# A change to a kernel

A Trainium2 kernel in raw Bass. Each change is traced through the code before it is run; then its result is given, and at the end why.

## The inputs

From the reference program:

~~~python
D_MODEL = 1024
BATCH = 1
SEQ = 256
DEPTH = 4
CHUNK = 64
N_MIXERS = 3
ALPHA = (2.0 * DEPTH) ** 0.25
BETA = (8.0 * DEPTH) ** -0.25
LN_EPS = 1e-5
RMS_EPS = 1e-5
N_SSD_LAYERS = (DEPTH + 2) // 3
N_SWA_LAYERS = (DEPTH + 1) // 3
N_CA_LAYERS = DEPTH // 3
SSD_D_INNER = 2 * D_MODEL
SSD_HEAD_DIM = 64
SSD_N_HEADS = SSD_D_INNER // SSD_HEAD_DIM
SSD_N_GROUPS = 4
SSD_HEADS_PER_GROUP = SSD_N_HEADS // SSD_N_GROUPS
SSD_D_STATE = 128
SSD_CONV = 4
SSD_CONV_DIM = SSD_D_INNER + 2 * SSD_N_GROUPS * SSD_D_STATE
SSD_IN_DIM = SSD_D_INNER + SSD_CONV_DIM + SSD_N_HEADS
SWA_N_HEADS = 16
SWA_N_KV_HEADS = 4
SWA_HEAD_DIM = D_MODEL // SWA_N_HEADS
SWA_GROUP = SWA_N_HEADS // SWA_N_KV_HEADS
SWA_WINDOW = 128
SWA_BAND_CHUNKS = SWA_WINDOW // CHUNK
SWA_IN_DIM = (SWA_N_HEADS + 2 * SWA_N_KV_HEADS) * SWA_HEAD_DIM
CA_N_HEADS = 16
CA_HEAD_DIM = D_MODEL // CA_N_HEADS
CA_PREV_CHUNKS = 8
CA_BAND = (CA_PREV_CHUNKS + 1) * CHUNK
CA_REL_CLIP = 128
MOE_N_EXPERTS = 16
~~~

The reference program's inputs, by name, type and shape:

~~~text
x: float32 [1, 256, 1024]
ssd_w_in: float32 [2, 1024, 5152]
ssd_conv_w: float32 [2, 4, 3072]
ssd_conv_b: float32 [2, 3072]
ssd_dt_bias: float32 [2, 32]
ssd_a_log: float32 [2, 32]
ssd_d_skip: float32 [2, 32]
ssd_norm_w: float32 [2, 2048]
ssd_w_out: float32 [2, 2048, 1024]
swa_w_in: float32 [1, 1024, 1536]
swa_sinks: float32 [1, 16]
swa_w_out: float32 [1, 1024, 1024]
ca_w_in: float32 [1, 1024, 3072]
ca_rel_bias: float32 [1, 16, 192]
ca_w_out: float32 [1, 1024, 1024]
router_w: float32 [1024, 16]
router_bias: float32 [16]
moe_w_gate: float32 [4, 16, 1024, 256]
moe_w_up: float32 [4, 16, 1024, 256]
moe_w_down: float32 [4, 16, 256, 1024]
ln_mix_g: float32 [4, 1024]
ln_mix_b: float32 [4, 1024]
ln_ffn_g: float32 [4, 1024]
ln_ffn_b: float32 [4, 1024]
~~~

## The kernel

This version passes the check below. Parts that the changes do not touch are left out, as marked.

~~~python
from contextlib import ExitStack
import concourse.bass as bass
from concourse import mybir
F32 = mybir.dt.float32
BF16 = mybir.dt.bfloat16
F32R = mybir.dt.float32r
I32 = mybir.dt.int32
ALU = mybir.AluOpType
ACT = mybir.ActivationFunctionType
AX = mybir.AxisListType
P = 128
D = 1024
T = 256
TT = T // P
KT = D // P
DEPTH = 4
CH = 64
ALPHA = (2.0 * DEPTH) ** 0.25
# ... lines 19 to 25 stand in the diff
CT_X = DI // P
CT_BC = XBC // P
CONV = 4
AH = 16
DH = 64
KVH = 4
REL_CLIP = 128
N_REL = CH - 1 + REL_CLIP + 1
NEG = -1.0e30
NE = 16
FF = D // 4
# ... lines 37 to 42 stand in the diff
PEEL = 2
CAP = CH
# ... lines 45 to 51 stand in the diff
N_IN = {SSD: (DI + XBC) // 256, SWA: 6, CA: 12}
N_OUT = {SSD: 8, SWA: 4, CA: 4}
UNIT0 = []
PROJ0 = []
_u = _p = 0
for _k in KINDS:
    UNIT0.append(_u)
    PROJ0.append(_p)
    _u += N_IN[_k] + N_OUT[_k]
    _p += N_IN[_k]
N_UNITS = _u
def trunk(nc, a, out):
    ctx = ExitStack()
    with ctx:
        def sb(name, shape, dt=F32):
            return ctx.enter_context(nc.sbuf_tensor(name, shape, dt))
        def sem(name):
            return ctx.enter_context(nc.semaphore(name))
        ring = sb("ring", [P, RING, UW])
        x = sb("x", [P, TT, D])
        ln_gb = sb("ln_gb", [P, 2, D])
# ... lines 73 to 77 left out
        d_rows = sb("d_rows", [CT_X, 2, 2])
# ... lines 79 to 87 left out
        rs = sb("rs", [P, TT])
        iota_c = sb("iota_c", [P, 2 * CAP])
        ident_r = sb("ident_r", [P, P], F32R)
        pick = sb("pick", [2 * NH, NH], F32R)
        ones_r = sb("ones_r", [P, P], F32R)
        triu_r = sb("triu_r", [P, P], F32R)
# ... lines 94 to 102 stand in the diff
            return moe_ctx.enter_context(nc.sbuf_tensor(name, shape, dt))
        slot_tok = mb("slot_tok", [P, NE, T], BF16)
        x_hi = mb("x_hi", [P, TT, D], F32R)
        x_lo = mb("x_lo", [P, TT, D], F32R)
        w_hi = [mb(f"{n}_hi", [P, UW], F32R) for n in ("gate", "up")]
        w_lo = [mb(f"{n}_lo", [P, UW], F32R) for n in ("gate", "up")]
# ... lines 109 to 123 left out
        y_hi = mb("y_hi", [P, 2, D], F32R)
        y_lo = mb("y_lo", [P, 2, D], F32R)
        moe_ctx.close()
        top = [0]
        def take(n, reset=None):
# ... lines 129 to 131 left out
            assert top[0] <= ARENA
# ... lines 133 to 136 left out
        sz = take(CT_X * T).rearrange("p (c t) -> p c t", t=T)
        xdt = take(TT * DI).rearrange("p (a c) -> p a c", a=TT)
        cbm = take(NG * SC).rearrange("p (g c) -> p g c", g=NG)
        seg = take(HB * SC).rearrange("p (g c) -> p g c", g=HB)
        dec = take(HB * SC).rearrange("p (g c) -> p g c", g=HB)
        mm_ = take(HB * SC).rearrange("p (g c) -> p g c", g=HB)
        dts = take(8 * TT * NH).rearrange("p (n c) -> p n c", n=8)
        par_rows = xdt[:, 0, 0:4 * P].rearrange("p (j n c) -> p j n c", j=2, n=2)
        gsum = take(NG * T, 0).rearrange("p (g t) -> p g t", g=NG)
# ... lines 146 to 150 left out
        v = take(TT * D).rearrange("p (a c) -> p a c", a=TT)
        oT = take(8 * T).rearrange("p (c t) -> p c t", t=T)
# ... lines 153 to 156 left out
        revx = take(384)
        rel = take(N_REL)
        ps = [ctx.enter_context(nc.psum_tensor(f"ps{i}", [P, 512], F32)) for i in range(8)]
        rev_dram = nc.dram_tensor("rev_dram", (AH, CH, 384), F32, kind="Internal").ap()
        loaded = [sem(f"loaded{s}") for s in range(RING)]
# ... lines 162 to 168 stand in the diff
            "dt_ps", "dt_abs", "dt_exp", "dt_u", "dt_ln", "dt_sb", "cum_ps", "cum_sb", "conv_acc", "conv_done",
            "cb_ps", "cb_sb", "xs_ps", "xdt_sb", "bc_ps", "seg_sb", "dec_sb", "m_sb", "y_ps", "y2_sb", "sq_sb",
            "ss_ps", "ss_sb", "ss_root", "yn_sb",
            "bias_sb", "rel_in", "rev_sb", "rev_out", "bias_in0", "bias_in1", "s_ps", "max_sb", "exp_sb", "p_sb", "pt_ps", "pt_sb", "o_ps", "o_sb",
            "rt_ps", "rt_exp", "gates_sb", "store", "pool_step")}
# ... lines 174 to 176 left out
            return par[:, j, 96 + t:97 + t]
        def par_cb(j, tile):
            return par[:, j, 96 + 32 + tile:97 + 32 + tile]
        def par_nw(j, t):
            return par[:, j, 96 + 64 + t:97 + 64 + t]
# ... lines 182 to 194 stand in the diff
        def landed(u):
            return sum(slot(n) == slot(u) for n in range(u + 1))
        def landed_moe(gw, o, e, n):
            return (gw * NE + o) * (16 * UPE // RING) + 16 * ((e * UPE + n) // RING + 1)
        def down_half(t, half):
            return t.rearrange("p (f n) -> p f n", f=FT)[:, :, half * 512:half * 512 + 512]
        lo_sems = (("gate_lo", 2), ("up_lo", 2), ("down_lo", 2))
        block = ctx.enter_context(nc.Block())
        @block.sync
        def _(sp):
            def put(u, src, g):
                L = max(n for n in range(DEPTH) if UNIT0[n] <= u)
                n = u - UNIT0[L]
# ... lines 208 to 212 left out
                dst = ring[:, slot(u), :].rearrange("p (a b) -> p a b", a=src.shape[1])
                if u == 1:
                    sp.wait_ge(S["x_in"], 16)
                sp.dma_start(dst, src).then_inc(loaded[slot(u)], 16)
# ... lines 217 to 231 left out
            for L in range(DEPTH):
                kind = KINDS[L]
                u = UNIT0[L]
                if kind == SSD:
                    j = occ[L]
                    for n, (what, i) in enumerate(order):
# ... lines 238 to 240 left out
                elif kind == SWA:
                    for n in range(N_IN[SWA]):
                        put(u + n, w_in_unit(a["swa_w_in"][0], 256 * n), g)
                    wo = a["swa_w_out"][0]
                else:
                    for n in range(N_IN[CA]):
                        put(u + n, w_in_unit(a["ca_w_in"][0], 256 * n), g)
                    wo = a["ca_w_out"][0]
                u += N_IN[kind]
                for n in range(N_OUT[kind]):
# ... lines 251 to 256 left out
                last = UNIT0[L] + N_IN[kind] + N_OUT[kind]
                views = (gate_v, up_v, down_v)
                def expert(gw, o, e, n):
                    k = e * UPE + n
                    if k < RING:
                        sp.wait_ge(*used(max(u for u in range(last - RING, last) if slot(u) == k)))
                    name, per = lo_sems[n]
                    sp.wait_ge(S[name], (gw * NE + o + (E0 + e - RING // UPE + 1)) * per)
                    dst = ring[:, k % RING, :]
# ... lines 266 to 285 left out
                sp.wait_ge(S["nwin_sb"], L + 1)
# ... lines 287 to 295 left out
        def _(pe):
            def unit_wait(u):
                pe.wait_ge(loaded[slot(u)], 16 * landed(u))
            def unit(u, r):
                return ring[:, slot(u), :].rearrange("p (a b) -> p a b", a=r)
            def turn_x(n):
# ... lines 302 to 306 left out
                for kp in range(4):
                    for k in (2 * kp, 2 * kp + 1):
                        for tt in range(TT):
                            c = (k % 2) * T + tt * P
                            t = pe.transpose(ps[kp][:, c:c + P], x[:, tt, k:D:KT], ident[:])
                    t.then_inc(S["xt_ps"], 1)
            def project_in(u, pg):
                unit_wait(u)
                if pg >= 4:
                    pe.wait_ge(S["proj_free"], pg - 3)
                w = unit(u, KT)
                for c in range(2):
                    for k in range(KT):
# ... lines 320 to 338 stand in the diff
                pe.wait_ge(S["par_rows_d"], 2)
                for j in range(2):
                    pe.transpose(ps[7][:, 176 * j:176 * j + 96], par_rows[0:96, j, 0, :], ident[0:96, 0:96])
                    t = pe.transpose(ps[7][:, 176 * j + 96:176 * j + 176], par_rows[0:80, j, 1, :], ident[0:80, 0:80])
                t.then_inc(S["par_ps"], 1)
# ... lines 344 to 346 left out
            def xt_wait(n):
                pe.wait_ge(S["xt_sb"], 4 * (n + 1))
            def ssd(L):
                j = occ[L]
                pg0 = PROJ0[L]
                u0 = UNIT0[L]
# ... lines 353 to 361 left out
                for n in range(4):
                    project_in(u0 + n, pg0 + n).then_inc(S["proj_ready"], 1)
# ... lines 364 to 373 left out
                for n in range(4, 12):
                    project_in(u0 + n, pg0 + n).then_inc(S["proj_ready"], 1)
                pe.wait_ge(S["conv_done"], j * CT_BC + 8)
                pe.wait_ge(S["cum_sb"], 2 * (j + 1))
                for g in range(NG):
                    bt, c_t = cv[:, CT_X + g, :], cv[:, CT_X + NG + g, :]
# ... lines 380 to 382 left out
                for n in range(12, 20):
                    project_in(u0 + n, pg0 + n).then_inc(S["proj_ready"], 1)
                pe.wait_ge(S["conv_done"], j * CT_BC + 24)
                for q in range(8):
                    tt, c4 = q % 2, q // 2
                    if q < 4:
                        pe.wait_ge(S["cb_sb"], NG * j + q + 1)
# ... lines 390 to 394 left out
                def bc(h):
                    if h == 0:
                        pe.wait_ge(S["proj_free"], pg0 + 20)
# ... lines 398 to 401 left out
                def yh(h):
# ... lines 403 to 405 left out
                    if h % 4 == 0 and h >= 16:
                        pe.wait_ge(S["y2_sb"], j * CT_X + 2 * (h // 4 - 3))
# ... lines 408 to 411 left out
                    pe.matmul(o[:, c:c + T], xdt[:, 0, h * DH:h * DH + DH], mm_[:, h % HB, 0:T], start=True, stop=False)
                    t = pe.matmul(o[:, c + P:c + T], xdt[:, 1, h * DH:h * DH + DH], mm_[:, h % HB, T:SC],
                                  start=False, stop=True)
                    t.then_inc(S["y_ps"], 1)
                def sumsq(g):
                    if g >= 1:
                        pe.wait_ge(S["ss_sb"], j * NG + g)
                    for c in range(4):
                        pe.wait_ge(S["sq_sb"], j * CT_X + 4 * g + c + 1)
# ... lines 421 to 428 left out
                    yh(h)
                    if h % 8 == 4 and h >= 8:
                        sumsq(h // 8 - 1)
                def ready(ct):
                    if ct == 0:
# ... lines 434 to 441 stand in the diff
                pg0, u0 = PROJ0[L], UNIT0[L]
                xt_wait(2 * L)
                nqk = 5 if kind == SWA else 8
                for n in range(nqk):
                    project_in(u0 + n, pg0 + n).then_inc(S["proj_ready"], 1)
                for n in range(nqk, N_IN[kind]):
                    pg = pg0 + n
                    unit_wait(u0 + n)
                    pe.wait_ge(S["proj_free"], pg - 3)
                    w = unit(u0 + n, KT)
# ... lines 452 to 455 left out
                    t.then_inc(S["proj_ready"], 1)
                pe.wait_ge(S["proj_free"], pg0 + N_IN[kind])
# ... lines 458 to 488 left out
                scores(0)
                scores(1)
                for h in range(AH):
                    turn_p(h)
                    if h + 2 < AH:
# ... lines 494 to 500 stand in the diff
                    for k in range(KT):
                        t = pe.matmul(ps[4][:, tt * NE:tt * NE + NE], xT[:, k, tt * P:tt * P + P], w_rt[:, k, :],
                                      start=k == 0, stop=k == KT - 1)
                t.then_inc(S["rt_ps"], 1)
                if L == 0:
                    pe.wait_ge(S["zeroed"], 6)
# ... lines 507 to 511 left out
                pe.matmul(ps[5][:, 2 * NE:3 * NE], ones_r[:, :], chosen[:, 1, :], start=False, stop=True)\
                    .then_inc(S["pos_ps"], 1)
                pe.wait_ge(S["nwin_sb"], L + 1)
# ... lines 515 to 518 left out
                pe.wait_ge(S["xlo_sb"], L + 1)
                def gather(bank, kp, pair):
                    for k in (2 * kp, 2 * kp + 1):
                        o = ps[bank][:, (k % 2) * T:(k % 2) * T + T].rearrange("p (e m c) -> p e m c", e=PAIR, m=2)
                        for part, src in enumerate((x_hi, x_lo)):
                            for tt in range(TT):
                                t = pe.matmul(o[:, :, part, :], src[:, tt, k:D:KT], disp[:, tt, pair, 0:CAP],
                                              start=tt == 0, stop=tt == TT - 1)
                    t.then_inc(S["fill_ps"], 1)
                def gate_up(gw, o, e):
                    E = gw * NE + o + (E0 + e)
                    pe.wait_ge(S["fill_sb"], gw * FILLS + o * 2 + (3 + 4 * (e // PAIR)))
                    pe.wait_ge(S["htl_sb"], E)
                    for n, (hi_ready, lo_ready, done) in enumerate((("gate_hi", "gate_lo", "gate_used"),
                                                                    ("up_hi", "up_lo", "up_used"))):
                        for k in range(KT):
# ... lines 535 to 537 left out
                            if n == 0 and k == KT - 2:
                                pe.wait_ge(S["fill_sb"], gw * FILLS + o * 2 + (4 + 4 * (e // PAIR)))
                            for m, w in enumerate((w_hi[n], w_lo[n])):
# ... lines 541 to 551 left out
                def down(gw, o, e):
# ... lines 553 to 555 left out
                    for half in range(2):
                        pe.wait_ge(S["down_hi"], 2 * E + half + 1)
                        pe.wait_ge(S["down_lo"], 2 * E + half + 1)
                        for f in range(FT):
                            for m, w in enumerate((w_hi[2], w_lo[2])):
                                c = f * D + half * 512
                                t = pe.matmul(ps[1 + half][:, :], hi_lo_h[:, f, :, :].rearrange("p m c -> p (m c)"), w[:, c:c + 512],
                                              start=f == 0 and m == 0, stop=f == FT - 1 and m == 1)
                        t.then_inc(S["yp_ps"], 1)
                def combine(gw, o, e):
                    E = gw * NE + o + (E0 + e)
                    pe.wait_ge(S["sel_tok"], E + 1)
                    for half in range(2):
                        pe.wait_ge(S["ylo_sb"], 2 * E + half + 1)
                        for tt in range(TT):
                            for y in (y_hi, y_lo):
                                t = pe.matmul(ps[4 + 2 * tt + half][:, :], sel[:, e % 2, tt * P:tt * P + P],
                                              y[:, e % 2, half * 512:half * 512 + 512], start=False, stop=False,
                                              skip_group_check=True)
                    t.then_inc(S["comb_ps"], 1)
                def slots(gw):
                    pe.wait_ge(S["gates_hl"], L + 1)
                    pe.wait_ge(S["disp_sb"], gw * 2 + 2)
# ... lines 579 to 582 left out
                    t.then_inc(S["gates_ps"], 1)
                    for q in range(NE // 2):
                        if q >= 3:
                            pe.wait_ge(S["tok_v" if (q - 3) % 2 else "tok_a"], gw * 4 + ((q - 3) // 2 + 1))
                        elif q == 2:
                            pe.wait_ge(S["gs_sb"], gw + 1)
# ... lines 589 to 592 left out
                        t.then_inc(S["pro_ps"], 1)
                    pe.wait_ge(S["tok_a"], gw * 4 + 4)
                    pe.wait_ge(S["tok_v"], gw * 4 + 4)
                def step(gw, o, e):
# ... lines 597 to 602 left out
                    for r in range(2):
                        if e < NE - PAIR:
                            n = 2 * (e % PAIR) + r
                            pair = bass.ds(o + (e // PAIR + 1) * PAIR, PAIR)
                            pe.wait_ge(S["fill_sb"], gw * FILLS + o * 2 + (4 + 4 * (e // PAIR) + n))
# ... lines 608 to 613 left out
                with pe.Fori(g, g1) as gw:
                    pe.wait_ge(S["disp_sb"], gw * 2 + 1)
                    for kp in range(4):
                        gather(kp, kp, slice(0, PAIR))
# ... lines 618 to 631 left out
            for L in range(DEPTH):
                if KINDS[L] == SSD:
# ... lines 634 to 641 left out
        def _(act):
# ... lines 643 to 654 left out
                act.dma_start(par_rows[64:80, j, 1, :], a["ssd_norm_w"][j].rearrange("(c p) -> c p", p=P)).then_inc(S["par_in"], 16)
            act.dma_start(d_rows[:, :, :], a["ssd_d_skip"].rearrange("j (c r) -> c j r", r=2)).then_inc(S["par_in"], 16)
            act.dma_start(a_row[0:1, :, :], a["ssd_a_log"].rearrange("(o j) h -> o j h", o=1)).then_inc(S["par_in"], 16)
            def xt_evac(n):
                for kp in range(4):
# ... lines 660 to 665 stand in the diff
                    act.activation(rs[:, tt:tt + 1], mv[:, tt, 1:2], ACT.Sqrt).then_inc(S["ln_root"], 1)
            def ssd(L):
                j = occ[L]
                pg0 = PROJ0[L]
                def silu_conv(n):
# ... lines 671 to 683 left out
                for n in range(12):
                    act.wait_ge(S["proj_ready"], pg0 + n + 1)
# ... lines 686 to 688 left out
                    act.activation(xbc[:, s:s + 2, 3:259], ps[(pg0 + n) % 4][:, :].rearrange("p (a t) -> p a t", a=2),
                                   ACT.Copy).then_inc(S["proj_free"], 1)
                    if n >= 1:
                        silu_conv(n - 1)
                silu_conv(11)
                for n in range(12, 20):
                    act.wait_ge(S["proj_ready"], pg0 + n + 1)
# ... lines 696 to 701 stand in the diff
                        act.wait_ge(S["m_sb"], j * NH + h - HB + 1)
                    act.activation(dec[:, h % HB, :], seg[:, h % HB, :], ACT.Exp).then_inc(S["dec_sb"], 1)
                    if h % 4 == 2 and h >= 4:
                        square(j, h // 4 - 1)
                for g in range(NG - 1):
# ... lines 707 to 712 stand in the diff
            def square(j, q):
                for c in (2 * q, 2 * q + 1):
                    act.wait_ge(S["y2_sb"], j * CT_X + c + 1)
                    if c >= 4:
                        act.wait_ge(S["ss_ps"], j * NG + c // 4)
                    act.activation(sq[:, c % 4, :], sz[:, c, :], ACT.Square).then_inc(S["sq_sb"], 1)
            def attention(L):
                m = att[L]
                kind = KINDS[L]
                pg0 = PROJ0[L]
                scale = float(DH) ** -0.5
                for n in range(4):
                    act.wait_ge(S["proj_ready"], pg0 + n + 1)
                    act.activation(qT[:, 2 * n:2 * n + 2, :], ps[(pg0 + n) % 4][:, :].rearrange("p (a t) -> p a t", a=2),
                                   ACT.Copy, scale=scale).then_inc(S["proj_free"], 1)
                if kind == SWA:
                    act.wait_ge(S["proj_ready"], pg0 + 5)
                    bank = ps[(pg0 + 4) % 4]
                    for g in range(KVH):
                        src = bank[DH * (g % 2):DH * (g % 2) + DH, (g // 2) * T:(g // 2) * T + T]
                        for half in range(2):
                            ins = act.activation(kT[DH * half:DH * half + DH, g, :], src, ACT.Copy)
                            if g == KVH - 1 and half == 1:
                                ins.then_inc(S["proj_free"], 1)
                    nv = 5
                else:
                    for n in range(4, 8):
                        act.wait_ge(S["proj_ready"], pg0 + n + 1)
                        act.activation(kT[:, 2 * n - 8:2 * n - 6, :],
                                       ps[(pg0 + n) % 4][:, :].rearrange("p (a t) -> p a t", a=2),
                                       ACT.Copy).then_inc(S["proj_free"], 1)
                    nv = 8
                for n in range(nv, N_IN[kind]):
                    act.wait_ge(S["proj_ready"], pg0 + n + 1)
# ... lines 747 to 752 stand in the diff
                    act.activation(lg[:, b, 0:P], lg[:, b, 0:P], ACT.Exp, bias=hst[:, b, 0:1],
                                   accum_out=hst[:, b, 2:3])
                    if kind == SWA:
                        act.activation(hst[:, b, 4:6], hst[:, b, 0:2], ACT.Exp, bias=sinks[:, h:h + 1])
                    act.activation(lg[:, b, P:SC], lg[:, b, P:SC], ACT.Exp, bias=hst[:, b, 1:2],
                                   accum_out=hst[:, b, 3:4]).then_inc(S["exp_sb"], 1)
                    act.wait_ge(S["pt_ps"], AH * m + h + 1)
                    if h >= 2:
                        act.wait_ge(S["o_ps"], AH * m + h - 1)
                    act.activation(pT[:, b, :], ps[2 + b][:, 0:SC], ACT.Copy).then_inc(S["pt_sb"], 1)
                    if h % 4 == 3:
                        act.wait_ge(S["o_ps"], AH * m + h + 1)
# ... lines 765 to 770 stand in the diff
                    c = slice(s * UW // 2, (s + 1) * UW // 2)
                    act.wait_ge(S["gate_used"], (gw * NE + o) * 2 + (2 * (E0 + e) + s - 1))
                    act.activation(w_hi[0][:, c], ring[:, e * UPE % RING, c], ACT.Copy).then_inc(S["gate_hi"], 1)
            def down_high(gw, o, e, half):
                act.wait_ge(loaded_moe[(e * UPE + 2) % RING], landed_moe(gw, o, e, 2))
                act.wait_ge(S["yp_ps"], (gw * NE + o) * 2 + (2 * (E0 + e) + half - 1))
                act.activation(down_half(w_hi[2][:, :], half), down_half(ring[:, (e * UPE + 2) % RING, :], half), ACT.Copy)\
                    .then_inc(S["down_hi"], 1)
            def moe(L, g):
                act.activation(x_hi[:, :, :], x[:, :, :], ACT.Copy).then_inc(S["xhi_sb"], 1)
# ... lines 781 to 783 left out
                act.wait_ge(S["nwin_sb"], L + 1)
                g1 = act.snap(g + act.value_load(nwin[0:1, 0:1], min_val=1, max_val=T // CAP))
                def fill_evac(gw, o, n, buf, kp, bank):
                    act.wait_ge(S["fill_ps"], gw * FILLS + o * 2 + (n + 1))
                    act.activation(xg[:, buf, 2 * kp:2 * kp + 2, :, :].rearrange("p k e c -> p (k e c)"),
                                   ps[bank][:, :], ACT.Copy).then_inc(S["fill_sb"], 1)
                def step(gw, o, e):
# ... lines 791 to 793 left out
                    if e < NE:
                        act.wait_ge(S["up_used"], 2 * E + 2)
                        act.activation(fold[:, :], ps[0][CAP:P, :], ACT.Copy).then_inc(S["fold_sb"], 1)
                    if e == 0:
                        for q in range(0, NE // 2, 2):
                            act.wait_ge(S["pro_ps"], gw * (NE // 2) + (q + 1))
                            act.activation(slot_tok[:, 2 * q:2 * q + 2, :],
                                           ps[SLOT_BANKS[q % 3]][:, :].rearrange("p (e t) -> p e t", e=2), ACT.Copy)\
                                .then_inc(S["tok_a"], 1)
                    if 1 <= e <= NE:
                        act.wait_ge(S["comb_ps"], E - 2)
                        if e == 1:
                            act.wait_ge(S["tok_a"], gw * 4 + 4)
                            act.wait_ge(S["tok_v"], gw * 4 + 4)
                        act.activation(sel[:, (e - 1) % 2, :].unsqueeze(1), slot_tok[:, bass.ds(o + (e - 1), 1), :], ACT.Copy)\
                            .then_inc(S["sel_tok"], 1)
                    for half in range(2):
                        if 1 <= e <= NE:
                            c = slice(half * 512, half * 512 + 512)
                            act.wait_ge(S["yp_ps"], 2 * E + (half - 1))
                            act.activation(y_hi[:, (e - 1) % 2, c], ps[1 + half][:, :], ACT.Copy).then_inc(S["yhi_sb"], 1)
                        if half == 0 and e < NE:
                            act.wait_ge(S["sum_sb"], E + 1)
                            act.activation(sil[:, :], gu[:, 0:FF], ACT.Silu).then_inc(S["sil_sb"], 1)
                    for r in range(2):
# ... lines 819 to 822 left out
                        if r == 0 and e < NE:
                            act.wait_ge(S["ht_ps"], E + 1)
                            act.activation(hi_lo_h[:, :, 0, :], ps[0][:, 0:FT * CAP].rearrange("p (f c) -> p f c", f=FT),
                                           ACT.Copy).then_inc(S["hth_sb"], 1)
# ... lines 827 to 847 left out
            for L in range(DEPTH):
                if KINDS[L] == SSD:
# ... lines 850 to 860 left out
        def _(dve):
# ... lines 862 to 867 left out
            for to, of in ((ident_r, ident[:, :]), (ones_r, ones[:, :]), (triu_r, triu[:, 0:P])):
                dve.tensor_copy(to[:, :], of).then_inc(S["zeroed"], 1)
            for n in range(2):
                dve.tensor_copy(pick[n * NH:n * NH + NH, :], ident[0:NH, 0:NH]).then_inc(S["zeroed"], 1)
            dve.memset(zero[:, :].bitcast(F32), 0.0).then_inc(S["zeroed"], 1)
            dve.wait_ge(S["par_in"], 16 * 8)
            dve.wait_ge(S["pool_step"], 1)
            for j in range(2):
                dve.tensor_copy(par_rows[0:CT_X, j, 1, :].rearrange("c (r q) -> c r q", r=2),
                                d_rows[:, j, :].unsqueeze(2).to_broadcast([CT_X, 2, DH])).then_inc(S["par_rows_d"], 1)
            dve.wait_ge(S["par_ps"], 1)
# ... lines 879 to 884 stand in the diff
                for tt in range(TT):
                    for half in range(2):
                        c = slice(half * 512, half * 512 + 512)
                        dve.scalar_tensor_tensor(x[:, tt, c], x[:, tt, c], ALPHA, ps[4 + 2 * tt + half][:, :],
                                                 ALU.mult, ALU.add).then_inc(S["res_done"], 1)
                for tt in range(TT):
                    for half in range(2):
                        c = slice(half * 512, half * 512 + 512)
                        dve.wait_ge(S["res_done"], 4 * n + 2 * tt + half + 1)
                        ins = dve.bn_stats(st[:, tt, half, :], x[:, tt, c])
# ... lines 895 to 897 left out
                dve.wait_ge(S["lngb_in"], 32 * (n + 1))
                for tt in range(TT):
                    dve.wait_ge(S["ln_root"], TT * n + tt + 1)
                    dve.reciprocal(rs[:, tt:tt + 1], rs[:, tt:tt + 1]).then_inc(S["ln_rs"], 1)
                    link(dve.scalar_tensor_tensor(x[:, tt, :], x[:, tt, :], mv[:, tt, 0:1], ln_gb[:, 0, :],
                                                  ALU.subtract, ALU.mult))
# ... lines 904 to 906 left out
            def ssd(L):
# ... lines 908 to 917 left out
                link(dve.scalar_tensor_tensor(dts[:, 7, :], dts[:, 4, :], 1.0, dts[:, 2, :], ALU.subtract, ALU.subtract))
                link(dve.reciprocal(dts[:, 2, :], dts[:, 4, :]))
                link(dve.tensor_tensor(dts[:, 7, :], dts[:, 7, :], dts[:, 2, :], ALU.mult))
                link(dve.tensor_tensor(dts[:, 6, :], dts[:, 6, :], dts[:, 7, :], ALU.subtract))
# ... lines 922 to 928 left out
                def conv(n):
                    dve.wait_ge(S["proj_free"], PROJ0[L] + n + 1)
# ... lines 931 to 953 left out
                for lo_c, hi_c, src in ((0, T, 0), (T, SC, P)):
                    ins = dve.tensor_tensor(acT[NH:2 * NH, lo_c:hi_c], ps[6][0:NH, src:T], acT[NH:2 * NH, lo_c:hi_c].bitcast(F32),
                                            ALU.subtract)
# ... lines 957 to 959 left out
                for g in range(NG):
                    dve.wait_ge(S["cb_ps"], NG * j + g + 1)
# ... lines 962 to 971 left out
                def gating(c):
# ... lines 973 to 975 left out
                    dve.tensor_tensor(sz[:, c, :], ytmp[:, c % 2, :], sz[:, c, :], ALU.mult).then_inc(S["y2_sb"], 1)
                def mean_square(g):
                    dve.wait_ge(S["ss_ps"], NG * j + g + 1)
                    dve.tensor_scalar(gsum[:, g, :], ps[3][:, (g % 2) * T:(g % 2) * T + T], 1.0 / (DI // NG), EPS,
                                      ALU.mult, ALU.add).then_inc(S["ss_sb"], 1)
                def group_norm(g):
                    dve.wait_ge(S["ss_root"], NG * j + g + 1)
                    link(dve.reciprocal(gsum[:, g, :], gsum[:, g, :]))
# ... lines 984 to 989 stand in the diff
                    dve.wait_ge(S["bc_ps"], j * NH + h + 1)
                    if h >= HB:
                        dve.wait_ge(S["dec_sb"], j * NH + h - HB + 1)
                    dve.tensor_scalar(seg[:, h % HB, 0:T], ps[h % 3][:, 0:T], acs[:, 0, h:h + 1], 0.0,
                                      ALU.subtract, ALU.min).then_inc(S["seg_sb"], 1)
                    dve.tensor_scalar(seg[:, h % HB, T:SC], ps[h % 3][:, T:SC], acs[:, 1, h:h + 1], 0.0,
                                      ALU.subtract, ALU.min).then_inc(S["seg_sb"], 1)
                    if h % 4 == 1 and h >= 4:
                        gating(2 * (h // 4) - 2)
                        gating(2 * (h // 4) - 1)
                    if h in (15, 23, 31):
                        mean_square(h // 8 - 1)
# ... lines 1002 to 1010 stand in the diff
                if kind == CA:
                    dve.wait_ge(S["rel_in"], 16)
                    dve.tensor_copy(revx[0:AH, 0:127], rel[0:AH, N_REL - 1:N_REL].to_broadcast([AH, 127]))
                    dve.tensor_copy(revx[0:AH, 127:127 + N_REL], rel[0:AH, ::-1])
                    dve.tensor_copy(revx[0:AH, 127 + N_REL:384], rel[0:AH, 0:1].to_broadcast([AH, 384 - 127 - N_REL]))\
                        .then_inc(S["rev_sb"], 1)
                for h in range(AH):
# ... lines 1018 to 1036 left out
                    else:
                        dve.tensor_scalar(hst[:, b, 0:2], hst[:, b, 6:8], -1.0, None, ALU.mult).then_inc(S["max_sb"], 1)
                    dve.wait_ge(S["exp_sb"], AH * m + h + 1)
                    if kind == SWA:
                        link(dve.tensor_tensor(hst[:, b, 2:4], hst[:, b, 2:4], hst[:, b, 4:6], ALU.add))
                    link(dve.reciprocal(hst[:, b, 8:10], hst[:, b, 2:4]))
# ... lines 1043 to 1048 stand in the diff
                    dve.wait_ge(S[("gate_hi", "up_hi")[n]], (gw * NE + o) * 2 + (2 * (E0 + e) + s + 1))
                    dve.tensor_tensor(w_lo[n][:, c], ring[:, (e * UPE + n) % RING, c], w_hi[n][:, c].bitcast(F32),
                                      ALU.subtract).then_inc(S[("gate_lo", "up_lo")[n]], 1)
            def up_high(gw, o, e):
                dve.wait_ge(loaded_moe[(e * UPE + 1) % RING], landed_moe(gw, o, e, 1))
                for s in range(2):
                    c = slice(s * UW // 2, (s + 1) * UW // 2)
                    dve.wait_ge(S["up_used"], (gw * NE + o) * 2 + (2 * (E0 + e) + s - 1))
                    dve.tensor_copy(w_hi[1][:, c], ring[:, (e * UPE + 1) % RING, c]).then_inc(S["up_hi"], 1)
            def moe(L, g):
# ... lines 1059 to 1063 left out
                dve.wait_ge(S["xhi_sb"], L + 1)
                dve.tensor_tensor(x_lo[:, :, :], x[:, :, :], x_hi[:, :, :].bitcast(F32), ALU.subtract).then_inc(S["xlo_sb"], 1)
# ... lines 1066 to 1086 left out
                link(dve.tensor_scalar(small(11, 4), best, 1.0, -NEG, ALU.subtract, ALU.mult))
# ... lines 1088 to 1100 left out
                dve.tensor_tensor(gates[:, :, :, 1], R(0), gates[:, :, :, 0].bitcast(F32), ALU.subtract).then_inc(S["gates_hl"], 1)
                dve.wait_ge(S["pos_ps"], L + 1)
# ... lines 1103 to 1105 left out
                dve.tensor_scalar(posm[:, :, :], posm[:, :, :], -1.0, None, ALU.add).then_inc(S["posm_sb"], 1)
# ... lines 1107 to 1110 left out
                dve.tensor_copy(nwin[0:1, 0:1], m1[0:1, 13:14]).then_inc(S["nwin_sb"], 1)
                dve.wait_ge(S["nwin_sb"], L + 1)
                dve.wait_ge(S["posm_sb"], L + 1)
                g1 = dve.snap(g + dve.value_load(nwin[0:1, 0:1], min_val=1, max_val=T // CAP))
                def y_low(gw, o, e, half):
                    E = gw * NE + o + (E0 + e)
                    c = slice(half * 512, half * 512 + 512)
                    dve.wait_ge(S["yhi_sb"], 2 * E + half + 1)
                    dve.tensor_tensor(y_lo[:, e % 2, c], ps[1 + half][:, :], y_hi[:, e % 2, c].bitcast(F32), ALU.subtract)\
                        .then_inc(S["ylo_sb"], 1)
                def step(gw, o, e):
# ... lines 1122 to 1127 left out
                    if e == 0:
                        dve.wait_ge(S["gates_ps"], gw + 1)
                        dve.tensor_reduce(gate_slot[:, :], ps[1][:, 0:2 * NE].rearrange("p (e m) -> p e m", m=2), AX.X, ALU.add)\
                            .then_inc(S["gs_sb"], 1)
                        for q in range(1, NE // 2, 2):
                            dve.wait_ge(S["pro_ps"], gw * (NE // 2) + (q + 1))
                            dve.tensor_copy(slot_tok[:, 2 * q:2 * q + 2, :],
                                            ps[SLOT_BANKS[q % 3]][:, :].rearrange("p (e t) -> p e t", e=2)).then_inc(S["tok_v"], 1)
                        dve.wait_ge(S["gs_sb"], gw + 1)
# ... lines 1137 to 1146 left out
                    if e < NE:
                        dve.wait_ge(S["hth_sb"], E + 1)
                        dve.tensor_tensor(hi_lo_h[:, :, 1, :], ps[0][:, 0:FT * CAP].rearrange("p (f c) -> p f c", f=FT),
                                          hi_lo_h[:, :, 0, :].bitcast(F32), ALU.subtract).then_inc(S["htl_sb"], 1)
                    if e + 1 < NE:
                        low(gw, o, e + 1, 1)
                def one_hot_slots(experts):
                    n = experts.stop - experts.start
                    dve.tensor_tensor(disp[:, :, experts, :],
                                      posm[:, :, experts].unsqueeze(3).to_broadcast([P, TT, n, 2 * CAP]),
                                      iota_c[:, :].unsqueeze(1).unsqueeze(1).to_broadcast([P, TT, n, 2 * CAP]), ALU.is_equal)\
                        .then_inc(S["disp_sb"], 1)
                with dve.Fori(g, g1) as gw:
                    dve.wait_ge(S["comb_ps"], gw * NE + E0)
                    one_hot_slots(slice(0, PAIR))
                    one_hot_slots(slice(PAIR, NE))
# ... lines 1163 to 1166 left out
                    dve.wait_ge(S["disp_sb"], gw * 2 + 2)
                    dve.tensor_scalar(posm[:, :, :], posm[:, :, :], -float(CAP), None, ALU.add).then_inc(S["win_done"], 1)
                    dve.wait_ge(S["win_done"], gw + 1)
# ... lines 1170 to 1179 left out
                dve.nop().then_inc(S[name], E0 * n)
            dve.nop().then_inc(S["h_sb"], E0 - 1)
            g = 0
            for L in range(DEPTH):
                if KINDS[L] == SSD:
# ... lines 1185 to 1191 stand in the diff
                norm(2 * L + 1)
        @block.gpsimd
        def _(pool):
            pool.dma_start(x[:], a["x"][0].rearrange("(t p) d -> p t d", p=P)).then_inc(S["x_in"], 16)
            pool.dma_start(w_rt[:, :, :], a["router_w"].rearrange("(p k) e -> p k e", k=KT)).then_inc(S["rt_in"], 16)
# ... lines 1197 to 1209 left out
            def gains(n):
# ... lines 1211 to 1213 left out
                for i, w in enumerate((g, b)):
                    pool.dma_start(ln_gb[:, i, :], a[w][n // 2:n // 2 + 1, :].to_broadcast([P, D])).then_inc(S["lngb_in"], 16)
            def ssd(L):
                j = occ[L]
                for h in range(NH):
                    pool.wait_ge(S["dec_sb"], j * NH + h + 1)
                    pool.wait_ge(S["cb_sb"], NG * (j + 1))
                    if h >= HB:
                        pool.wait_ge(S["y_ps"], j * NH + h - HB + 1)
                    pool.tensor_tensor(mm_[:, h % HB, :], dec[:, h % HB, :], cbm[:, h // HPG, :], ALU.mult)\
                        .then_inc(S["m_sb"], 1)
            def mask(rows, b, cols, at):
                pool.memset(bias[rows, b, cols], NEG).then_inc(S["bias_sb"], 1)
                pool.wait_ge(S["bias_sb"], at)
            def swa():
# ... lines 1229 to 1236 left out
                mask(slice(0, CH), 0, slice(CH, P), 1)
                mask(slice(0, CH), 0, slice(P + 3 * CH, SC), 2)
                mask(slice(0, P), 0, slice(P, P + CH), 3)
                mask(slice(CH, P), 0, slice(P + CH, P + 2 * CH), 4)
            def ca():
                pool.wait_ge(S["ln_done"], TT * 4)
                pool.dma_start(rel[0:AH, :], a["ca_rel_bias"][0]).then_inc(S["rel_in"], 16)
                for b in range(2):
                    mask(slice(0, CH), b, slice(CH, P), 5 + 2 * b)
                    mask(slice(0, CH), b, slice(P + 3 * CH, SC), 6 + 2 * b)
                pool.wait_ge(S["rev_sb"], 1)
                pool.dma_start(rev_dram, revx[0:AH, :].unsqueeze(1).to_broadcast([AH, CH, 384])).then_inc(S["rev_out"], 16)
            def moe(L, g):
                pool.wait_ge(S["nwin_sb"], L + 1)
                g1 = pool.snap(g + pool.value_load(nwin[0:1, 0:1], min_val=1, max_val=T // CAP))
                with pool.Fori(g, g1) as gw:
                    with pool.Fori(0, NE // BODY) as i:
                        for b in range(BODY):
                            for half in range(2):
                                pool.wait_ge(S["down_hi"], (gw * NE + i * BODY) * 2 + (2 * (E0 + b) + half + 1))
                                w, hi, lo = (down_half(t, half)
                                             for t in (ring[:, (b * UPE + 2) % RING, :], w_hi[2][:, :], w_lo[2][:, :]))
                                pool.tensor_tensor(lo, w, hi.bitcast(F32), ALU.subtract).then_inc(S["down_lo"], 1)
# ... lines 1260 to 1263 left out
            for L in range(DEPTH):
                if KINDS[L] == SSD:
                    ssd(L)
                elif KINDS[L] == SWA:
# ... lines 1268 to 1277 left out
def kernel(**inputs):
# ... lines 1279 to 1288 left out
    out = nc.dram_tensor("out", (T, D), _mybir.dt.float32, kind="ExternalOutput").ap()
    trunk(nc, aps, out)
    r = _run(nc, [arrays], core_ids=[0])
    return r.results[0]["out"].reshape(1, T, D)
~~~

## The check

Each version is built for the chip and then run in the instruction-level simulator with its race detector on. The run must end, and the outputs must be finite and agree with the reference within bounds. A version can fail by a data race, a semaphore race, a deadlock, NaN or inf, wrong values, a read of memory that it has not written, or a refusal by the build. The simulator fills memory that was never written with NaN and refuses most reads of bytes that still belong to an earlier tile.

## Change 1, to the kernel above

~~~diff
--- before.py
+++ after.py
@@ -19,7 +19,7 @@
 EPS = 1e-5
 DI = 2 * D
 NH = 32
-HB = 4
+HB = 3
 NG = 4
 HPG = NH // NG
 XBC = DI + 2 * NG * 128
@@ -37,6 +37,7 @@
 FT = FF // P
 UW = 2048
 RING = 6
+LB = 4
 UPE = 3
 BODY = 4
 SLOT_BANKS = (2, 3, 1)
@@ -45,7 +46,7 @@
 PAIR = 2
 E0 = 2
 FILLS = 4 * NE // PAIR
-ARENA = 26400
+ARENA = 24900
 SC = P + T
 SSD, SWA, CA = 0, 1, 2
 KINDS = [i % 3 for i in range(DEPTH)]
@@ -94,9 +95,13 @@
         zero = sb("zero", [1, 512], F32R)
         nwin = sb("nwin", [1, 1], I32)
         mix_ctx = ExitStack()
+        with nc.sbuf_tensor("lhs_parts", [P, LB, 2, T], F32R) as lhs_parts:
+            pass
         xT = mix_ctx.enter_context(nc.sbuf_tensor("xT", [P, KT, T], F32))
         arena = mix_ctx.enter_context(nc.sbuf_tensor("arena", [P, ARENA], F32))
         acT = mix_ctx.enter_context(nc.sbuf_tensor("acT", [2 * NH, SC], F32R))
+        out_hi = mix_ctx.enter_context(nc.sbuf_tensor("out_hi", [P, 2, D], F32R))
+        out_lo = mix_ctx.enter_context(nc.sbuf_tensor("out_lo", [P, 2, D], F32R))
         mix_ctx.close()
         moe_ctx = ExitStack()
         def mb(name, shape, dt=F32):
@@ -162,7 +167,7 @@
         loaded_moe = [sem(f"loaded_moe{s}") for s in range(RING)]
         S = {n: sem(n) for n in (
             "consts", "par_in", "w_dt_in", "par_rows_d", "par_ps", "par_sb", "a_exp", "a_ps", "a_sb", "rt_in", "x_in",
-            "xt_ps", "xt_sb", "proj_ready", "proj_free", "lngb_in", "out_used", "pos_ps", "nwin_sb", "disp_sb", "xhi_sb", "xlo_sb", "pro_ps", "fill_ps", "fill_sb", "tok_a", "tok_v", "gates_ps", "gates_hl", "gs_sb", "win_done", "posm_sb", "zeroed",
+            "xt_ps", "xt_sb", "proj_ready", "proj_free", "lngb_in", "out_used", "out_hi", "out_lo", "lhs_hi", "lhs_lo", "pos_ps", "nwin_sb", "disp_sb", "xhi_sb", "xlo_sb", "pro_ps", "fill_ps", "fill_sb", "tok_a", "tok_v", "gates_ps", "gates_hl", "gs_sb", "win_done", "posm_sb", "zeroed",
             "gate_used", "up_used", "ht_ps", "yp_ps", "comb_ps", "gate_hi", "down_hi", "fold_sb", "sil_sb", "hth_sb", "yhi_sb", "sel_sb", "sel_tok",
             "up_hi", "gate_lo", "up_lo", "sum_sb", "h_sb", "htl_sb", "ylo_sb", "down_lo", "res_done",
             "ln_stats", "ln_root", "ln_rs", "ln_done", "dve_step", "act_step",
@@ -182,13 +187,15 @@
         occ = {0: 0, 3: 1}
         att = {1: 0, 2: 1}
         order = [("xbc", n) for n in (8, 9, 10, 11, 0, 1, 2, 3, 4, 5, 6, 7)] + [("z", n) for n in range(8)]
+        def tile0(L):
+            return 2 * sum(N_OUT[k] for k in KINDS[:L])
         def used(u):
             L = max(n for n in range(DEPTH) if UNIT0[n] <= u)
             n = u - UNIT0[L]
             if n < N_IN[KINDS[L]]:
                 return S["proj_ready"], PROJ0[L] + n + 1
             n -= N_IN[KINDS[L]]
-            return S["out_used"], sum(N_OUT[k] for k in KINDS[:L]) + n + 1
+            return S["out_lo"], tile0(L) + 2 * n + 2
         def slot(u):
             L = max(n for n in range(DEPTH) if UNIT0[n] <= u)
             return (u - UNIT0[L]) % RING
@@ -320,19 +327,19 @@
                         t = pe.matmul(ps[pg % 4][:, c * T:c * T + T], w[:, k, c * P:c * P + P], xT[:, k, :],
                                       start=k == 0, stop=k == KT - 1)
                 return t
-            def project_out(L, lhs, n_ct, ready):
-                u0 = UNIT0[L] + N_IN[KINDS[L]]
-                for n in range(n_ct // 2):
-                    unit_wait(u0 + n)
-                    w = unit(u0 + n, 2)
-                    for r in range(2):
-                        ct = 2 * n + r
-                        ready(ct)
-                        for tt in range(TT):
-                            for half in range(2):
-                                t = pe.matmul(ps[4 + 2 * tt + half][:, :], lhs[:, ct, tt * P:tt * P + P],
-                                              w[:, r, half * 512:half * 512 + 512],
-                                              start=ct == 0, stop=ct == n_ct - 1)
+            def project_out(L, n_ct, ready):
+                for ct in range(n_ct):
+                    q = tile0(L) + ct
+                    ready(ct)
+                    pe.wait_ge(S["lhs_lo"], q + 1)
+                    pe.wait_ge(S["out_lo"], q + 1)
+                    for tt in range(TT):
+                        tok = slice(tt * P, tt * P + P)
+                        for half in range(2):
+                            c = slice(half * 512, half * 512 + 512)
+                            for n, (part, w) in enumerate(((0, out_hi), (0, out_lo), (1, out_hi))):
+                                t = pe.matmul(ps[4 + 2 * tt + half][:, :], lhs_parts[:, ct % LB, part, tok], w[:, ct % 2, c],
+                                              start=ct == 0 and n == 0, stop=ct == n_ct - 1 and n == 2)
                     t.then_inc(S["out_used"], 1)
             def parameters():
                 pe.wait_ge(S["par_in"], 16 * 8)
@@ -434,8 +441,7 @@
                         pe.wait_ge(S["y2_sb"], CT_X * (j + 1))
                     if ct == 1:
                         sumsq(NG - 1)
-                    pe.wait_ge(S["yn_sb"], j * CT_X + ct + 1)
-                project_out(L, sz, CT_X, ready)
+                project_out(L, CT_X, ready)
             def attention(L):
                 m = att[L]
                 kind = KINDS[L]
@@ -494,7 +500,7 @@
                         scores(h + 2)
                     pv(h)
                 pe.wait_ge(S["o_sb"], 4 * (m + 1))
-                project_out(L, oT, 8, lambda ct: None)
+                project_out(L, 8, lambda ct: None)
             def moe(L, g):
                 xt_wait(2 * L + 1)
                 for tt in range(TT):
@@ -660,6 +666,19 @@
                     act.wait_ge(S["xt_ps"], 4 * n + kp + 1)
                     act.activation(xT[:, 2 * kp:2 * kp + 2, :], ps[kp][:, :].rearrange("p (a t) -> p a t", a=2), ACT.Copy)\
                         .then_inc(S["xt_sb"], 1)
+            def out_high(L, ct):
+                q, u = tile0(L) + ct, UNIT0[L] + N_IN[KINDS[L]] + ct // 2
+                act.wait_ge(loaded[slot(u)], 16 * landed(u))
+                if q >= 2:
+                    act.wait_ge(S["out_used"], q - 1)
+                act.activation(out_hi[:, ct % 2, :], ring[:, slot(u), (ct % 2) * D:(ct % 2) * D + D], ACT.Copy)\
+                    .then_inc(S["out_hi"], 1)
+            def lhs_high(L, lhs, ct, ready, at):
+                q = tile0(L) + ct
+                act.wait_ge(S[ready], at)
+                if q >= LB:
+                    act.wait_ge(S["out_used"], q - LB + 1)
+                act.activation(lhs_parts[:, ct % LB, 0, :], lhs[:, ct, :], ACT.Copy).then_inc(S["lhs_hi"], 1)
             def norm(n):
                 for tt in range(TT):
                     act.wait_ge(S["ln_stats"], TT * n + tt + 1)
@@ -696,6 +715,8 @@
                     t0 = 2 * order[n][1]
                     act.activation(sz[:, t0:t0 + 2, :], ps[(pg0 + n) % 4][:, :].rearrange("p (a t) -> p a t", a=2),
                                    ACT.Silu).then_inc(S["proj_free"], 1)
+                out_high(L, 0)
+                out_high(L, 1)
                 for h in range(NH):
                     act.wait_ge(S["seg_sb"], 2 * (j * NH + h + 1))
                     if h >= HB:
@@ -707,6 +728,10 @@
                     root(j, g)
                 square(j, 7)
                 root(j, NG - 1)
+                for ct in range(CT_X):
+                    lhs_high(L, sz, ct, "yn_sb", j * CT_X + ct + 1)
+                    if ct + 2 < CT_X:
+                        out_high(L, ct + 2)
             def root(j, g):
                 act.wait_ge(S["ss_sb"], NG * j + g + 1)
                 act.activation(gsum[:, g, :], gsum[:, g, :], ACT.Sqrt).then_inc(S["ss_root"], 1)
@@ -747,6 +772,8 @@
                     c = 256 * (n - nv)
                     act.activation(v[:, :, c:c + 256], ps[(pg0 + n) % 4][:, :].rearrange("p (a t) -> p a t", a=2),
                                    ACT.Copy).then_inc(S["proj_free"], 1)
+                out_high(L, 0)
+                out_high(L, 1)
                 for h in range(AH):
                     act.wait_ge(S["max_sb"], AH * m + h + 1)
                     b = h % 2
@@ -765,6 +792,10 @@
                         c = h // 4
                         act.activation(oT[:, 2 * c:2 * c + 2, :], ps[4 + c][:, :].rearrange("p (a t) -> p a t", a=2),
                                        ACT.Copy).then_inc(S["o_sb"], 1)
+                for ct in range(8):
+                    lhs_high(L, oT, ct, "o_sb", 4 * m + ct // 2 + 1)
+                    if ct + 2 < 8:
+                        out_high(L, ct + 2)
             def gate_high(gw, o, e):
                 act.wait_ge(loaded_moe[e * UPE % RING], landed_moe(gw, o, e, 0))
                 for s in range(2):
@@ -879,6 +910,15 @@
             dve.tensor_copy(par[:, :, :].rearrange("p j c -> p (j c)"), ps[7][:, 0:2 * 176]).then_inc(S["par_sb"], 1)
             dve.wait_ge(S["a_ps"], 1)
             dve.tensor_copy(a_bc[:, :, :].rearrange("p a b -> p (a b)"), ps[6][:, 0:2 * NH]).then_inc(S["a_sb"], 1)
+            def out_low(L, ct):
+                q, u = tile0(L) + ct, UNIT0[L] + N_IN[KINDS[L]] + ct // 2
+                dve.wait_ge(S["out_hi"], q + 1)
+                dve.tensor_tensor(out_lo[:, ct % 2, :], ring[:, slot(u), (ct % 2) * D:(ct % 2) * D + D],
+                                  out_hi[:, ct % 2, :].bitcast(F32), ALU.subtract).then_inc(S["out_lo"], 1)
+            def lhs_low(L, lhs, ct):
+                dve.wait_ge(S["lhs_hi"], tile0(L) + ct + 1)
+                dve.tensor_tensor(lhs_parts[:, ct % LB, 1, :], lhs[:, ct, :], lhs_parts[:, ct % LB, 0, :].bitcast(F32),
+                                  ALU.subtract).then_inc(S["lhs_lo"], 1)
             def norm(n):
                 if n == 0:
                     dve.wait_ge(S["x_in"], 16)
@@ -984,6 +1024,11 @@
                     for c in range(4 * g, 4 * g + 4):
                         dve.scalar_tensor_tensor(sz[:, c, :], sz[:, c, :], par_nw(j, c), gsum[:, g, :],
                                                  ALU.mult, ALU.mult).then_inc(S["yn_sb"], 1)
+                def group_low(g):
+                    for c in range(4 * g, 4 * g + 4):
+                        lhs_low(L, sz, c)
+                        if c + 2 < CT_X:
+                            out_low(L, c + 2)
                 acs = dts[:, 7, :].rearrange("p (a h) -> p a h", a=TT)
                 dve.wait_ge(S["cum_sb"], 2 * (j + 1))
                 for h in range(NH):
@@ -1002,9 +1047,14 @@
                 gating(14)
                 gating(15)
                 group_norm(0)
-                mean_square(NG - 1)
+                out_low(L, 0)
+                out_low(L, 1)
                 for g in range(1, NG):
+                    group_low(g - 1)
+                    if g == 1:
+                        mean_square(NG - 1)
                     group_norm(g)
+                group_low(NG - 1)
             def attention(L):
                 m = att[L]
                 kind = KINDS[L]
@@ -1043,6 +1093,12 @@
                     dve.tensor_scalar(lg[:, b, 0:P], lg[:, b, 0:P], hst[:, b, 8:9], None, ALU.mult)
                     dve.tensor_scalar(lg[:, b, P:SC], lg[:, b, P:SC], hst[:, b, 9:10], None, ALU.mult)\
                         .then_inc(S["p_sb"], 1)
+                out_low(L, 0)
+                out_low(L, 1)
+                for ct in range(8):
+                    lhs_low(L, oT, ct)
+                    if ct + 2 < 8:
+                        out_low(L, ct + 2)
             def low(gw, o, e, n):
                 for s in range(2):
                     c = slice(s * UW // 2, (s + 1) * UW // 2)
@@ -1185,7 +1241,7 @@
                     ssd(L)
                 else:
                     attention(L)
-                dve.wait_ge(S["out_used"], sum(N_OUT[k] for k in KINDS[:L + 1]))
+                dve.wait_ge(S["out_used"], tile0(L + 1))
                 norm(2 * L)
                 g = moe(L, g)
                 dve.wait_ge(S["comb_ps"], g * NE + E0)
~~~

### Trace

**Step 1. Hunks in order.**
- `HB` 4→3: depth of `seg`, `dec`, `mm_` and the waits `h - HB + 1`.
- `LB = 4`: slots of `lhs_parts`.
- `ARENA` 26400→24900.
- `lhs_parts` is opened and closed before `xT`. `out_hi`, `out_lo` are added behind `acT`.
- Semaphores `out_hi`, `out_lo`, `lhs_hi`, `lhs_lo` are added.
- `tile0`; `used` for output units now returns `out_lo`.
- `project_out`: three F32R matmuls per tile and bank, banks 4 to 7, `out_used` per ct.
- `ready` loses its `yn_sb` wait; both callers change.
- ACT gains `out_high`, `lhs_high`, with calls in `ssd` and `attention`.
- DVE gains `out_low`, `lhs_low`, `group_low`, with calls. `mean_square(NG - 1)` moves.
- The `out_used` wait before `norm` becomes `tile0(L + 1)`.

**Step 2. Space.** `lhs_parts` holds 4·2·256·4 = 8192 bytes, and `xT` holds 8·256·4 = 8192, so the two share the same bytes. The mixer group is 8192 + 99600 + 1536 + 16384 = 125712 bytes against 115328 before. The MoE group overlaps it, and lines 109 to 123 are left out, so the total cannot be formed. In the arena, `seg`, `dec` and `mm_` shrink by 3·384 = 1152 words while the limit falls by 1500. Lines 133 to 136 are left out, so the assert cannot be settled. No failure can be shown here.

**Step 3. Does `lhs_parts` overwrite an `xT` still in use?** ACT's `lhs_high` follows its waits `proj_ready` up to `pg0 + 20` (SSD) or `pg0 + N_IN[kind]`. The Trainium skill's tensor engine page says that matmuls complete in program order, so earlier readers of `xT` are done. The next writer, `xt_evac`, waits for `xt_ps`, which PE raises after `project_out`. DVE's part-1 writes come after `lhs_hi`, and PE waits for `lhs_lo` before reading. The alias is ordered.

**Step 4. Counts.** `tile0` gives 0, 16, 24, 32 for L = 0..3, and 48 at the end. `out_used` increments at the indentation of the ct body, so 16, 8, 8, 16 agree. For ring reuse, unit n holds tiles 2n and 2n+1; the last `out_lo` on it is `tile0 + 2n + 2`, exactly what `used` returns. ACT's read precedes that through `out_hi`. For `out_high` q = 2, the wait is `out_used >= 1`, tile 0 consumed, slot 0 free. For `lhs_high` q = 4, the wait is `>= 1`, slot 0 free. At q = 47 the waits are 46 and 44, both right.

**Step 5. Operands.** `out_hi` and the parts are F32R SBUF tensors written by ACT and DVE, and both engines can write SBUF. The matmul output is 512 fp32, one bank. Start is set at ct 0, n 0 for each bank, and stop at the last product. This is sound.

**Step 6. `HB` = 3 in the head loop.** DVE `seg(h)` waits for `dec(h-3)`, ACT `dec(h)` for `m(h-3)`, and Pool `m(h)` for `y(h-3)`. At h = 3: seg needs `dec_sb >= 1`, dec needs `m_sb >= 1`, m needs `y_ps >= 1`, all from head 0. At h = 31 everything points to head 28. Each wait points backwards. DVE's gating at h = 5 reads heads 0 to 3, whose segs are already issued. ACT's square at h = 6 needs gating issued at DVE h = 5. The `bc` waits are left out (398 to 401), but DVE names banks `h % 3`, untouched. No cycle shows in the printed lines.

**Step 7. SSD tail, DVE queue, L = 0, j = 0.** Mean squares 0, 1, 2 are issued at h = 15, 23, 31. After the loop the queue is:
- `gating(14)`, `gating(15)`, `group_norm(0)`
- `out_low(L, 0)`, `out_low(L, 1)`
- g = 1: `group_low(0)`, then `mean_square(NG - 1)`, then `group_norm(1)`

`group_low(0)` begins with `lhs_low(L, sz, 0)`, which executes `dve.wait_ge(S["lhs_hi"], tile0(L) + ct + 1)`, so `lhs_hi >= 1`. What raises it?

**Step 8. SSD tail, ACT queue.** After the head loop the order is:
- the loop over `range(NG - 1)`, with `root(j, g)`
- `square(j, 7)`
- `root(j, NG - 1)`
- only then `for ct in range(CT_X): lhs_high(...)`

`out_high(L, 0)` and `(L, 1)` were issued before the heads, so DVE's two `out_low` calls pass. `root(j, 3)` executes `act.wait_ge(S["ss_sb"], NG * j + g + 1)`, so `ss_sb >= 4`. `mean_square` increments `ss_sb`; at this point it has run for 0, 1, 2, giving 3. The fourth is `mean_square(3)`, which stands behind `group_low(0)` on DVE.

ACT therefore waits for DVE's `mean_square(3)`, and DVE waits in `lhs_low(0)` for ACT's `lhs_high(0)`. Could another increment of `lhs_hi` satisfy it? The only one added is in `lhs_high`, and L = 0 has no earlier call.

**Step 9. The PE queue in the same place.** `ready(0)` waits for `y2_sb >= 16`, which passes after `gating(15)`. Then ct 0 waits for `lhs_lo >= 1`, which `lhs_low(0)` supplies. `sumsq(NG - 1)` is called from `ready(1)`, behind ct 0. `mean_square(3)` waits for `ss_ps >= 4`, given by that `sumsq`. So a second ring exists: ACT `root(3)` → DVE `mean_square(3)` → PE `sumsq(3)` → PE ct 0 → `lhs_lo` → DVE `lhs_low(0)` → `lhs_hi` → ACT behind `root(3)`. The order of waits on each queue is fixed by the program; no timing breaks either ring.

**Step 10. Attention tail.** ACT copies `oT` with `o_sb`, then runs `lhs_high` for ct 0, raising `lhs_hi`. DVE runs `lhs_low(0)`, `out_low(2)`, and so on. `out_high(2)` needs `out_used >= tile0 + 1`, raised by PE after tile 0, which needs only `lhs_low(0)` and `out_low(0)`. It advances, but the run does not reach it, since layer 0 is SSD.

**Step 11. Weighing.** The arena and SBUF totals remain open on unseen lines, and a build refusal would come earlier, but nothing printed supports one. The `lhs_parts` alias and the ring reuse are ordered. The stop in layer 0 follows on every schedule: `root(j, 3)` precedes `lhs_high(0)` on ACT while `lhs_low(0)` precedes `mean_square(3)` on DVE. The forecast is a hang with ACT held at `ss_sb >= 4`, DVE at `lhs_hi >= 1` and PE at `lhs_lo >= 1`.

Verdict before the run: it deadlocks (chance of passing: 3 in 100).

### Result

The version deadlocked.

~~~text
DeadlockException: Deadlock detected!
simulate(): machine quiescent with 19 timeline(s) still parked — deadlock:
  core 0 I-102: parked on SemWait { wait: SyncWait { sync_type: semaphore, id: 130, ant_name: Some("out_lo"), wait_mode: sem_ge_imm, wait_value: Some(4), wait_reg: None }, receive_overhead_ns: 0 }
  core 0 I-12060: parked on SemWait { wait: SyncWait { sync_type: semaphore, id: 131, ant_name: Some("lhs_hi"), wait_mode: sem_ge_imm, wait_value: Some(1), wait_reg: None }, receive_overhead_ns: 7 }
  core 0 I-15735: parked on SemWait { wait: SyncWait { sync_type: semaphore, id: 174, ant_name: Some("ln_done"), wait_mode: sem_ge_imm, wait_value: Some(2), wait_reg: None }, receive_overhead_ns: 8 }
[cut]
~~~

## Trying a fix

Steps 7 to 9 found this: I-12060, parked at `lhs_hi` 1, is `lhs_low(L, sz, 0)`; I-102, at `out_lo` 4, only follows. The repair must issue tiles 0 to 3 on ACT before `root(j, NG - 1)`, matching DVE's order and freeing both rings together.

~~~diff
--- before.py
+++ after.py
@@ -728,6 +728,7 @@
                     root(j, g)
                 square(j, 7)
-                root(j, NG - 1)
                 for ct in range(CT_X):
+                    if ct == 4:
+                        root(j, NG - 1)
                     lhs_high(L, sz, ct, "yn_sb", j * CT_X + ct + 1)
                     if ct + 2 < CT_X:
~~~

Tiles 0 to 3 need only `group_norm(0)`, and `out_high(L, 5)` precedes the root, so `group_low(0)` finishes. `square(j, 7)` still comes first, so `sumsq(3)` runs after tile 0 and `mean_square(3)` then feeds the root. `group_norm(3)` gets its root before it is needed. Counts and space are unchanged. The remaining risk is a race or wrong value in the attention tails or layer 3, which the stop hid; the printed waits there appear ordered. Chance of passing: 85 in 100.

The patched version passed the check.

The pass confirms the ACT reorder; the patched version was not run on a chip. It cures both rings and keeps the whole change; the last root now stands behind tiles 0 to 3. No other printed tail needs it. "must issue tiles 0 to 3 on ACT before": moving `sumsq(NG - 1)` and `mean_square(NG - 1)` ahead would serve too (not run). "need only `group_norm(0)`": tiles 1 to 3 also follow `sumsq(NG - 1)` on PE. I-102's reading rests on left-out lines.

## Why change 1 failed

The deciding rule is the code's program order on each queue; the Trainium skill's PSUM page states that the ScalarE and VectorE queues are strict FIFO. Before the change, `mean_square(NG - 1)` followed `group_norm(0)` directly, and PE's tile 0 waited for `yn_sb` from that same `group_norm(0)`, so neither stood behind ACT's last root. A chip would therefore hang as well (not run).

The trace in hindsight. The forecast was right. Steps 7 and 8 decided it by laying the two queues side by side, and step 9's longer ring through PE is also real; the patched version opens both.

Step 3 tested the alias only against `xT`; the MoE tensors that overlap the mixer group were not examined. Step 2 left the arena assert and the SBUF total open on left-out lines. The result settles both, since the simulator ran a built program. Step 6 rested partly on the left-out `bc` lines. The patched version keeps `HB = 3` and the same aliases, and it passed in the simulator.

To carry over. When a change adds a handshake between in-order engine queues beside an existing one, write every queue involved in program order and check that no chain of waits returns to its start. An engine may wait for something that another has placed behind a wait of its own, as long as that wait does not depend, directly or through a third queue, on what the first engine still holds back.
